# A change to a kernel

A Trainium2 kernel in raw Bass. Each change is traced through the code before it is run; then its result is given, and at the end why.

## The inputs

From the reference program:

~~~python
D_MODEL = 1024
BATCH = 1
SEQ = 1024
DEPTH = 1
DEC_BATCH = 8
DEC_SEQ = 8
PAST_LEN = 2048
PAGE_SIZE = 128
HEAD_DIM = 64
MIX_WIDTH = D_MODEL
RET_HEADS = MIX_WIDTH // 2 // HEAD_DIM
SWA_HEADS = MIX_WIDTH // 2 // HEAD_DIM
SWA_KV_HEADS = 2
SWA_GROUP = SWA_HEADS // SWA_KV_HEADS
WINDOW = 128
SWA_BLOCK = WINDOW
RET_CHUNK = 128
D_FF = ((8 * D_MODEL // 3 + 127) // 128) * 128
RET_W = RET_HEADS * HEAD_DIM
SWA_W = SWA_HEADS * HEAD_DIM
KV_W = SWA_KV_HEADS * HEAD_DIM
IN_COLS = 4 * RET_W + SWA_W + 2 * KV_W
LN_EPS = 1e-5
GN_EPS = 1e-5
DN_ALPHA = (2.0 * DEPTH) ** 0.25
DN_BETA = (8.0 * DEPTH) ** -0.25
kernel_name = "hymba_retention_swa_sink_macaron_deepnorm_step"
_drawn_inputs = setup_inputs
def setup_inputs(seed: int = 0) -> dict:
    key = jax.random.key(seed)
    ks = jax.random.split(key, 18)
    n = lambda i, shape: jax.random.normal(ks[i], shape, jnp.float32)
    return {
        "x_prompt": n(0, (BATCH, SEQ, D_MODEL)),
        "x_sample": n(1, (DEC_BATCH, DEC_SEQ, D_MODEL)),
        "state_ret": 0.5 * n(2, (DEPTH, DEC_BATCH, RET_HEADS, HEAD_DIM, HEAD_DIM)),
        "cache_swa_k": n(3, (DEPTH, DEC_BATCH, WINDOW, SWA_KV_HEADS, HEAD_DIM)),
        "cache_swa_v": n(4, (DEPTH, DEC_BATCH, WINDOW, SWA_KV_HEADS, HEAD_DIM)),
        "ln_gain": 1.0 + 0.02 * n(5, (DEPTH, 3, D_MODEL)),
        "ln_bias": 0.02 * n(6, (DEPTH, 3, D_MODEL)),
        "w_in": n(7, (DEPTH, D_MODEL, IN_COLS)) * D_MODEL ** -0.5,
        "ret_gn_w": 1.0 + 0.02 * n(8, (DEPTH, RET_W)),
        "swa_sinks": 0.5 * n(9, (DEPTH, SWA_HEADS)),
        "w_out": n(10, (DEPTH, MIX_WIDTH, D_MODEL)) * (MIX_WIDTH ** -0.5 * DN_BETA),
        "ffn1_gate": n(11, (DEPTH, D_MODEL, D_FF)) * D_MODEL ** -0.5,
        "ffn1_up": n(12, (DEPTH, D_MODEL, D_FF)) * D_MODEL ** -0.5,
        "ffn1_down": n(13, (DEPTH, D_FF, D_MODEL)) * (D_FF ** -0.5 * DN_BETA),
        "ffn2_gate": n(14, (DEPTH, D_MODEL, D_FF)) * D_MODEL ** -0.5,
        "ffn2_up": n(15, (DEPTH, D_MODEL, D_FF)) * D_MODEL ** -0.5,
        "ffn2_down": n(16, (DEPTH, D_FF, D_MODEL)) * (D_FF ** -0.5 * DN_BETA),
    }
def setup_inputs(seed=0):
    import zlib
    import numpy as np
    out = dict(_drawn_inputs(seed))
    spreads = {}
    factors = {'ret_gn_w': 8.0, 'swa_sinks': 7.676}
    for name, (base, spread) in spreads.items():
        noise = np.random.default_rng([zlib.crc32(name.encode()), seed]).standard_normal(out[name].shape)
        drawn = base * np.exp(spread * noise) if base else spread * noise
        out[name] = __import__('jax').numpy.asarray(drawn.astype(out[name].dtype))
    for name, factor in factors.items():
        out[name] = (out[name] * factor).astype(out[name].dtype)
    return out
~~~

## The kernel

This version passes the check below. Parts that the changes do not touch are left out, as marked.

~~~python
from contextlib import ExitStack
import numpy as np
import concourse.bass as bass
from concourse import mybir
F32 = mybir.dt.float32
F32R = mybir.dt.float32r
ACT = mybir.ActivationFunctionType
ALU = mybir.AluOpType
AX = mybir.AxisListType
P = 128
D_MODEL = 1024
D_FF = 2816
# ... lines 13 to 15 left out
DEC_BATCH, DEC_SEQ = 8, 8
DEC = DEC_BATCH * DEC_SEQ
TOK = SEQ + DEC
HEADS, HD = 8, 64
PAIRS = HEADS // 2
KVH = 2
GROUP = HEADS // KVH
# ... lines 23 to 28 left out
CHUNKS = [(0, 362), (362, 726), (726, TOK)]
# ... lines 30 to 51 left out
    def put(self, name, shape, dtype=F32):
        t = self.nc.alloc_sbuf_tensor_at(name, shape, dtype, offset=self.at)
        self.at += -(-int(np.prod(shape[1:])) * 4 // 32) * 32
        return t
# ... lines 56 to 60 left out
def load_stage(core, x_in, small_in, small, ones_mean, ones_head, eps, acc, xh, xl):
    sem = lambda n: core.semaphore("load_" + n)
    x_loaded = [sem(f"x_loaded{c}") for c in range(len(CHUNKS))]
    small_loaded, hi_done, lo_done, scaled, filled = map(
        sem, ("small_loaded", "hi_done", "lo_done", "scaled", "filled"))
# ... lines 66 to 84 left out
    def vector(dve):
        for c, (a, b) in enumerate(CHUNKS):
            dve.wait_ge(hi_done, c + 1)
            dve.tensor_tensor(xl[:, :, a:b], acc[:, :, a:b], xh[:, :, a:b].bitcast(F32),
                              ALU.subtract).then_inc(lo_done, 1)
            dve.wait_ge(lo_done, c + 1)
            dve.tensor_scalar(acc[:, :, a:b], acc[:, :, a:b], 2 * ALPHA, None, ALU.mult).then_inc(scaled, 1)
    return Stage(sync_x=sync_x, sync_small=sync_small, gpsimd=gpsimd, scalar=scalar, vector=vector,
                 x_ready=lo_done, acc_ready=(scaled, len(CHUNKS)))
def ffn_stage(core, tag, at, stage_at, w_in, acc, xh, xl, x_ready, x_halves, acc_ready, norm, last_norm=None,
              room=None):
# ... lines 96 to 102 left out
    stage = Layout(core.nc, stage_at).put(tag + "stage", [P, 3, D_MODEL])
    GATE, UP, DOWN = range(3)
    NC_ = len(CHUNKS)
    DOWNS = KT * NC_
    sem = lambda n: core.semaphore(tag + n)
    gate_ps, up_ps, down_ps = core.banks[0:2], core.banks[2:4], core.banks[4:8]
    staged = [sem(f"staged{j}") for j in range(3)]
# ... lines 110 to 133 left out
    def sync_early(sp):
        if room:
            sp.wait_ge(*room)
        for j in range(3):
            sp.dma_start(stage[:, j, :], w_in[0, :, j, :]).then_inc(staged[j], 16)
    def sync(sp):
        with sp.Fori(1, FT) as f:
            for j in (GATE, UP):
                sp.wait_ge(gu_split, 2 * f - 1 + j)
                sp.dma_start(stage[:, j, :], w_in[bass.ds(f, 1), :, j, :].rearrange("a p n -> (a p) n")).then_inc(staged[j], 16)
            sp.wait_ge(down_split, f)
            sp.dma_start(stage[:, DOWN, :], w_in[bass.ds(f, 1), :, DOWN, :].rearrange("a p n -> (a p) n")).then_inc(staged[DOWN], 16)
    def round_part(act, f, s, j):
        act.wait_ge(staged[j], 16 * f + 16)
        act.activation(w_hi[s][j][:, :, :].rearrange("p k n -> p (k n)"), stage[:, j, :],
# ... lines 149 to 152 left out
    def scalar(act):
# ... lines 154 to 166 left out
        def step(f, s):
# ... lines 168 to 171 left out
            for c in range(NC_):
# ... lines 173 to 191 left out
        if norm.xh is not None:
            norm.round(act, 0)
        norm.square(act, 1)
    def split(pool, f, s):
        for j, done in ((GATE, gu_split), (UP, gu_split), (DOWN, down_split)):
            pool.wait_ge(hi_done, 3 * f + j + 1)
            pool.tensor_tensor(w_lo[s][j][:, :, :].rearrange("p k n -> p (k n)"), stage[:, j, :],
# ... lines 199 to 207 left out
    def tensor(pe):
# ... lines 209 to 217 left out
        def gate_up(f, s, c, between=lambda: None):
            if isinstance(f, int) and f == 0:
                pe.wait_ge(x_ready, x_halves * (c + 1))
            pe.wait_ge(pair_free, number(f, c) + (2 if isinstance(f, int) and (f, c) == LAST[-1] else 1))
            gate_or_up(f, s, c, GATE)
            between()
            gate_or_up(f, s, c, UP)
        def down(f, s):
            pe.wait_ge(down_split, f + 1)
            n = 0
            for d in range(KT):
                for c, (a, b) in enumerate(CHUNKS):
                    if d == 0:
                        pe.wait_ge(h_lo_done, number(f, c) + 1)
                    pe.wait_ge(down_free, DOWNS * f + n + 1 + DOWNS - 4)
                    three_passes(pe, down_ps[n % 4][:, 0:b - a],
                                 (w_hi[s][DOWN][:, d, :], w_lo[s][DOWN][:, d, :]),
                                 (h_hi[s][:, a:b], h_lo[s][:, a:b]), True, True).then_inc(down_done, 1)
                    n += 1
        def last_downs(c):
            a, b = CHUNKS[c]
            pe.wait_ge(h_lo_done, max(number(A, c), number(B, c)) + 1)
            if c == 0:
                pe.wait_ge(down_split, FT)
            for d in range(KT):
                n = KT * c + d
                pe.wait_ge(down_free, DOWNS * (A + 1) + n + 1 - 4)
                for f, s in ((A, 0), (B, 1)):
                    mm = three_passes(pe, down_ps[n % 4][:, 0:b - a],
                                      (w_hi[s][DOWN][:, d, :], w_lo[s][DOWN][:, d, :]),
                                      (h_hi[s][:, a:b], h_lo[s][:, a:b]), f == A, f == B)
                mm.then_inc(down_done, 1)
        def step(f, s):
            for c in range(NC_):
# ... lines 252 to 261 stand in the diff
        down(A - 1, 1)
        gate_up(A, 0, 1)
        gate_up(B, 1, 0)
        gate_up(B, 1, 1)
        last_downs(0)
        pe.wait_ge(pair_free, 2 + number(B, 1) + 1)
        gate_up(A, 0, 2, between=lambda: norm.mean(pe, 0))
        last_downs(1)
        norm.variance(pe, 0)
        gate_up(B, 1, 2)
        norm.mean(pe, 1)
        last_downs(2)
    def vector(dve):
        def h_chunk(f, s, c):
            a, b = CHUNKS[c]
            if not (isinstance(f, int) and f == 0):
                dve.wait_ge(h_lo_done, number(f, c) - 2)
            dve.wait_ge(silu_done, number(f, c) + 1)
            dve.wait_ge(up_done, number(f, c) + 1)
            at = buffer_of(f, s, c)
            dve.tensor_tensor(h_full[:, at, 0:b - a], up_ps[pair_of(f, s, c)][:, 0:b - a],
                              silu[:, at, 0:b - a], ALU.mult).then_inc(pair_free, 1)
        def split_h(f, s, c):
            a, b = CHUNKS[c]
            dve.wait_ge(h_hi_done, number(f, c) + 1)
            dve.tensor_tensor(h_lo[s][:, a:b], h_full[:, buffer_of(f, s, c), 0:b - a],
                              h_hi[s][:, a:b].bitcast(F32), ALU.subtract).then_inc(h_lo_done, 1)
# ... lines 289 to 297 left out
        def add_down(f, ns=range(DOWNS)):
            for n in ns:
                d, (a, b) = n // NC_, CHUNKS[n % NC_]
# ... lines 301 to 304 left out
        def add_last(c, ds=range(KT)):
            a, b = CHUNKS[c]
            for d in ds:
                n = KT * c + d
                dve.wait_ge(down_free, DOWNS * A + NC_ * d + c + 1)
# ... lines 310 to 336 left out
        norm.normalise(dve, 0)
# ... lines 338 to 344 left out
        norm.normalise(dve, 1)
        norm.centre(dve, 2)
        norm.fold(dve, 2)
        norm.normalise(dve, 2)
# ... lines 349 to 352 left out
class Norm:
    def __init__(self, core, tag, scale, acc, gain, bias, ones_mean, eps, work, rstd, banks,
# ... lines 355 to 359 left out
        sem = lambda n: core.semaphore(tag + n)
        self.gathered, self.mean_done, self.centred, self.squared, self.folded, self.var_done = map(
            sem, ("gathered", "mean_done", "centred", "squared", "folded", "var_done"))
        self.std_done, self.rstd_done, self.scaled, self.affine, self.hi_done, self.lo_done = map(
            sem, ("std_done", "rstd_done", "scaled", "affine", "hi_done", "lo_done"))
        self.rescaled, self.stored = sem("rescaled"), sem("stored")
        self.x_ready = self.lo_done
# ... lines 367 to 369 left out
    def mean(self, pe, c):
        a, b = CHUNKS[c]
        pe.wait_ge(self.gathered, 3 * c + 3)
        pe.matmul(self.mean_ps[:, 0:b - a], self.ones[:, :], self.work[:, 0, a:b],
                  start=True, stop=True).then_inc(self.mean_done, 1)
    def variance(self, pe, c):
        a, b = CHUNKS[c]
        pe.wait_ge(self.folded, 3 * c + 3)
        if c:
            pe.wait_ge(self.std_done, c)
        pe.matmul(self.var_ps[:, 0:b - a], self.ones[:, :], self.work[:, 0, a:b],
                  start=True, stop=True).then_inc(self.var_done, 1)
    def add_tiles(self, dve, c, src, done):
        a, b = CHUNKS[c]
        dve.tensor_tensor(self.work[:, 0:4, a:b], src[:, 0:4, a:b], src[:, 4:8, a:b], ALU.add).then_inc(done, 1)
        for i, n in enumerate((2, 1)):
            dve.wait_ge(done, 3 * c + i + 1)
            dve.tensor_tensor(self.work[:, 0:n, a:b], self.work[:, 0:n, a:b], self.work[:, n:2 * n, a:b],
                              ALU.add).then_inc(done, 1)
    def gather(self, dve, c, acc_done):
        dve.wait_ge(*acc_done)
        if c:
            dve.wait_ge(self.centred, 2 * c)
        self.add_tiles(dve, c, self.acc, self.gathered)
    def centre(self, dve, c, halves=(0, 1)):
        a, b = CHUNKS[c]
        dve.wait_ge(self.mean_done, c + 1)
        for h in halves:
            k = self.half(h)
            dve.tensor_tensor(self.acc[:, k, a:b], self.acc[:, k, a:b],
                              self.mean_ps[:, 0:b - a].unsqueeze(1).to_broadcast([P, KT // 2, b - a]),
                              ALU.subtract).then_inc(self.centred, 1)
    def fold(self, dve, c):
# ... lines 403 to 408 stand in the diff
        dve.wait_ge(self.rstd_done, c + 1)
        dve.wait_ge(self.centred, 2 * c + 2)
        for h in range(2):
            k = self.half(h)
# ... lines 413 to 418 stand in the diff
                i = dve.tensor_scalar(self.acc[:, k, a:b], self.acc[:, k, a:b], self.gain[:, k:k + 1],
                                      self.bias[:, k:k + 1], ALU.mult, ALU.add)
            i.then_inc(self.affine, 1)
    def low_part(self, eng, c, halves=(0, 1)):
        a, b = CHUNKS[c]
        for h in halves:
            k = self.half(h)
            eng.wait_ge(self.hi_done, 2 * c + h + 1)
            if c or h:
                eng.wait_ge(self.lo_done, 2 * c + h)
            eng.tensor_tensor(self.xl[:, k, a:b], self.acc[:, k, a:b], self.xh[:, k, a:b].bitcast(F32),
                              ALU.subtract).then_inc(self.lo_done, 1)
    def finish(self, dve, c):
        a, b = CHUNKS[c]
        dve.wait_ge(self.lo_done, 2 * c + 2)
        dve.tensor_scalar(self.acc[:, :, a:b], self.acc[:, :, a:b], self.rescale, None,
                          ALU.mult).then_inc(self.rescaled, 1)
    def square(self, act, c):
        a, b = CHUNKS[c]
        for h in range(2):
            k = self.half(h)
            act.wait_ge(self.centred, 2 * c + h + 1)
            act.activation(self.work[:, k, a:b], self.acc[:, k, a:b], ACT.Square,
                           scale=self.scale).then_inc(self.squared, 1)
    def deviation(self, act, c):
        a, b = CHUNKS[c]
        act.wait_ge(self.var_done, c + 1)
        act.activation(self.rstd[:, a:b], self.var_ps[:, 0:b - a], ACT.Sqrt,
                       bias=self.eps[:, 0:1]).then_inc(self.std_done, 1)
    def round(self, act, c):
        a, b = CHUNKS[c]
        for h in range(2):
            act.wait_ge(self.affine, 2 * c + h + 1)
            k = self.half(h)
            act.activation(self.xh[:, k, a:b], self.acc[:, k, a:b], ACT.Copy).then_inc(self.hi_done, 1)
# ... lines 454 to 460 left out
def weight_buffers(m, tag):
    stage = m.put(tag + "stage", [P, 2, D_MODEL])
    w_hi = [m.put(f"{tag}w_hi{s}", [P, D_MODEL], F32R) for s in range(2)]
    w_lo = [m.put(f"{tag}w_lo{s}", [P, D_MODEL], F32R) for s in range(2)]
    return stage, w_hi, w_lo
# ... lines 466 to 475 left out
def retention_projection_stage(core, at, first_at, w_in, w_small, xh, xl, ident, q_t, k_t, gate_t, k_tok, v_tok,
                               norm, room, banks_free):
# ... lines 478 to 486 left out
    stage = first.put(tag + "stage", [P, 2, D_MODEL])
    Q, K, V, GATE = range(4)
    TILES = 4 * PAIRS
    FIRST = [(c, j) for c in range(len(CHUNKS)) for j in range(4)]
    sem = lambda n: core.semaphore(tag + n)
    proj_ps, turn_ps = core.banks[4:8], core.banks[0:3]
    staged = [sem(f"staged{s}") for s in range(2)]
    hi_done, lo_done = sem("hi_done"), sem("lo_done")
# ... lines 495 to 500 left out
    def sync_early(sp):
        for s in range(2):
            sp.dma_start(stage[:, s, :], w_in[s]).then_inc(staged[s], 16)
    def sync(sp):
        with sp.Fori(1, TILES // 2) as i:
            for s in range(2):
                sp.wait_ge(lo_done, 2 * i + s - 1)
                sp.dma_start(stage[:, s, :], w_in[bass.ds(2 * i + s, 1), :, :].rearrange("a p n -> (a p) n")).then_inc(staged[s], 16)
    def round_tile(act, t, j):
        act.wait_ge(staged[j % 2], 32 * t + 16 * (j // 2) + 16)
        act.activation(w_hi[j][:, :], stage[:, j % 2, :], ACT.Copy).then_inc(hi_done, 1)
# ... lines 512 to 514 left out
    def scalar(act):
# ... lines 516 to 546 left out
        act.wait_ge(*room)
# ... lines 548 to 551 left out
        norm.round(act, 1)
        norm.square(act, 2)
        for n, (c, j) in enumerate(FIRST):
            if n == 3:
                norm.deviation(act, 2)
            if n == 6:
                norm.round(act, 2)
# ... lines 559 to 565 left out
    def split(pool, t, j):
        pool.wait_ge(hi_done, 4 * t + j + 1)
        pool.tensor_tensor(w_lo[j][:, :], stage[:, j % 2, :], w_hi[j][:, :].bitcast(F32),
                           ALU.subtract).then_inc(lo_done, 1)
# ... lines 570 to 597 left out
    def tensor(pe):
# ... lines 599 to 604 left out
        def project(t, j):
            pe.wait_ge(lo_done, 4 * t + j + 1)
# ... lines 607 to 618 left out
        for n, (c, j) in enumerate(FIRST):
            if c == 0:
                pe.wait_ge(lo_done, j + 1)
            if n == 1:
                norm.variance(pe, 1)
            if n == 2:
                norm.mean(pe, 2)
            if n == 5:
                norm.variance(pe, 2)
# ... lines 628 to 638 left out
    def vector(dve):
        dve.sem_inc(turn_free, 3)
        dve.wait_ge(zeroed, 2)
        def step(t):
            for j in (K, V):
                for n, (u0, u1) in enumerate(TURN_BATCHES):
                    dve.wait_ge(turned, 6 + 6 * t + 3 * (j - K) + n + 1)
                    heads = bass.ds(t * P, P)
                    for u in range(u0, u1):
                        rows = P if u < BLOCKS else DEC
                        ps = turn_ps[n][0:rows, P * (u - u0):P * (u - u0) + P]
                        if j == V:
                            i = dve.tensor_copy(v_tok[0:rows, u, heads], ps)
                        else:
                            decay = (k_decay if u < BLOCKS else k_decay_dec)[0:rows, bass.ds(2 * t, 2)]
                            i = dve.tensor_tensor(
                                k_tok[0:rows, u, heads].rearrange("p (h n) -> p h n", h=2),
                                ps.rearrange("p (h n) -> p h n", h=2),
                                decay.unsqueeze(2).to_broadcast([rows, 2, HD]), ALU.mult)
                    i.then_inc(turn_free, 1)
        with dve.Fori(0, PAIRS) as t:
            step(t)
    return Stage(sync_early=sync_early, scalar_early=scalar_early, gpsimd_early=gpsimd_early,
                 gpsimd_second=gpsimd_second, weights_split=(lo_done, TILES), end=stage_at,
                 ready=[(proj_free, 4 + 3 * TILES), (k_copied, 3 + 3 * PAIRS), (turn_free, 3 + 6 * PAIRS)],
                 sync=sync, scalar=scalar, gpsimd=gpsimd, tensor=tensor, vector=vector)
def retention_stage(core, at, tables_at, tables_room, ready, tables, g_chunk, g_dec, state_in, q_t, k_t, k_tok, v_tok, state_out,
                    state_dec_out):
    tag = "rt_"
    m = Layout(core.nc, at)
    early = Layout(core.nc, tables_at)
# ... lines 670 to 681 stand in the diff
    score_ps, out_ps, kv_ps = [core.banks[4:6], core.banks[6:8]], core.banks[0:2], core.banks[2:4]
    mask_in, decay_in, tables_in, dec_in = map(sem, ("mask_in", "decay_in", "tables_in", "dec_in"))
    scored, masked, q_ready, kv_done, state_done, out_done, out_read, owned, stored, dec_state_done, \
        zeroed = map(sem, ("scored", "masked", "q_ready", "kv_done", "state_done", "out_done",
                           "out_read", "owned", "stored", "dec_state_done", "zeroed"))
    def tokens(n):
        a, b = tile_tokens(n)
        return a, b, b - a
    def head(t, h):
        return slice(HD * (2 * t + h), HD * (2 * t + h) + HD)
    def wait_ready(eng):
        for semaphore, value in ready:
            eng.wait_ge(semaphore, value)
    def sync(sp):
        sp.wait_ge(*tables_room)
        sp.dma_start(mask[:, :, :, :], tables["mask"]).then_inc(mask_in, 16)
        sp.dma_start(q_decay[:, :, :], tables["q_decay"]).then_inc(decay_in, 16)
        sp.dma_start(mask_dec[:, :, :, :], tables["mask_dec"]).then_inc(tables_in, 16)
        wait_ready(sp)
        sp.dma_start(q_decay_dec[:, :, :], tables["q_decay_dec"]).then_inc(tables_in, 16)
        sp.dma_start(own[:, :], tables["own"]).then_inc(tables_in, 16)
        sp.dma_start(state_dec[:, :, :, :], state_in).then_inc(dec_in, 16)
        sp.wait_ge(state_done, PAIRS * BLOCKS)
        sp.dma_start(state_out, state[(BLOCKS - 1) % 2][:, :, :]).then_inc(stored, 16)
        sp.wait_ge(dec_state_done, PAIRS)
        sp.dma_start(state_dec_out, state_dec[:, :, :, :]).then_inc(stored, 16)
    def gpsimd(pool):
        wait_ready(pool)
        pool.wait_ge(decay_in, 16)
        for n in range(LAST + 1):
# ... lines 712 to 717 left out
            pool.tensor_tensor(q_dec[n % 2][:, :, 0:w], q_t[:, :, a:b], decay[:, :, :],
                               ALU.mult).then_inc(q_ready, 1)
            if n >= 1:
                hd = n - 1
                pool.tensor_tensor(
                    v_own[:, hd, :, :],
                    v_tok[0:DEC, LAST, HD * hd:HD * hd + HD].unsqueeze(1).to_broadcast([DEC, DEC_BATCH, HD]),
                    own[0:DEC, :].unsqueeze(2).to_broadcast([DEC, DEC_BATCH, HD]),
                    ALU.mult).then_inc(owned, 1)
    def tensor(pe):
# ... lines 728 to 745 left out
        def output(n):
# ... lines 747 to 757 left out
            for h in range(2):
                d = slice(HD * h, HD * h + HD)
                for t in range(PAIRS):
                    mm = pe.matmul(out_ps[h][d, w * t:w * t + w], v_tok[:, n, head(t, h)],
                                   probs[n % 2][:, h, w * t:w * t + w], start=True, stop=n == 0)
                    if n == LAST:
                        for s in range(DEC_BATCH):
                            i = slice(DEC_SEQ * s, DEC_SEQ * s + DEC_SEQ)
                            mm = pe.matmul(out_ps[h][d, w * t + i.start:w * t + i.stop],
                                           state_dec[d, t, s, :], q_dec[n % 2][d, t, i],
                                           start=False, stop=s == DEC_BATCH - 1)
                    elif n >= 1:
                        mm = pe.matmul(out_ps[h][d, w * t:w * t + w], state[(n - 1) % 2][d, t, :],
                                       q_dec[n % 2][d, t, 0:w], start=False, stop=True)
# ... lines 772 to 782 left out
        for t in range(PAIRS):
# ... lines 784 to 788 left out
            for h in range(2):
                mm = pe.matmul(kv_ps[t % 2][HD * h:HD * h + HD, :], k_tok[0:DEC, LAST, head(t, h)],
                               v_own[:, 2 * t + h, :, :].rearrange("p b e -> p (b e)"), start=True, stop=True)
            mm.then_inc(kv_done, 1)
    def vector(dve):
        wait_ready(dve)
        dve.wait_ge(mask_in, 16)
        for n in range(LAST + 1):
            a, b, w = tokens(n)
            if n == LAST:
                dve.wait_ge(tables_in, 48)
                dve.wait_ge(out_done, n - 1)
                dve.memset(probs[n % 2][DEC:P, :, :], 0.0).then_inc(zeroed, 1)
            for h in range(2):
# ... lines 803 to 806 left out
                dve.tensor_tensor(probs[n % 2][0:w, h, 0:w * PAIRS], score_ps[n % 2][h][0:w, 0:w * PAIRS],
# ... lines 808 to 836 left out
    return Stage(sync=sync, gpsimd=gpsimd, tensor=tensor, vector=vector, scalar=scalar, outputs_stored=(stored, 32))
def group_norm_and_projection_stage(core, at, at_small, gn_sum, gn_spread, ones_head, eps, gn_w, o_t, gate_t,
                                    mix_hi, mix_lo, w_in, xh, xl, ident, q_t, k_t, v_tok, room):
    tag = "gp_"
    K, V = PAIRS, PAIRS + 1
    TILES = PAIRS + 2
    N = len(CHUNKS)
    small = Layout(core.nc, at_small)
    stage = small.put(tag + "stage", [P, 2, D_MODEL])
    v_turn = small.put(tag + "v_turn", [P, TOK])
    w_lo1 = small.put(tag + "w_lo1", [P, D_MODEL], F32R)
    m = Layout(core.nc, at)
    w_hi = [m.put(f"{tag}w_hi{s}", [P, D_MODEL], F32R) for s in range(2)]
    w_lo = [m.put(tag + "w_lo0", [P, D_MODEL], F32R), w_lo1]
    sum_w = m.put(tag + "sum_w", [P, PAIRS, HEADS])
    spread_w = m.put(tag + "spread_w", [HEADS, PAIRS, P])
    squares = [m.put(f"{tag}squares{i}", [P, PAIRS, CW]) for i in range(2)]
    rstd = m.put(tag + "rstd", [HEADS, CW])
    sem = lambda n: core.semaphore(tag + n)
    mean_ps, var_ps, spread_ps, ps = core.banks[0:2], core.banks[2], core.banks[3:5], core.banks[5:8]
    turn_ps = core.banks[0:2]
    tables_in, mean_done, centred, squared, var_done, std_done, rstd_done, spread_done, scaled, \
        gated, mix_hi_done, mix_lo_done = map(sem, (
            "tables_in", "mean_done", "centred", "squared", "var_done", "std_done", "rstd_done",
            "spread_done", "scaled", "gated", "mix_hi_done", "mix_lo_done"))
    staged = [sem(f"staged{s}") for s in range(2)]
    hi_done, lo_done = sem("hi_done"), sem("lo_done")
# ... lines 864 to 876 stand in the diff
            a, b = CHUNKS[c]
            for t in range(PAIRS):
                u = PAIRS * c + t
                if u >= 2:
                    pe.wait_ge(centred, u - 1)
                pe.matmul(mean_ps[u % 2][:, 0:b - a], ones_head[:, :], o_t[:, t, a:b],
                          start=True, stop=True).then_inc(mean_done, 1)
        def variance(c):
            a, b = CHUNKS[c]
            pe.wait_ge(squared, c + 1)
            if c:
                pe.wait_ge(std_done, c)
            for t in range(PAIRS):
                mm = pe.matmul(var_ps[0:HEADS, 0:b - a], sum_w[:, t, :], squares[c % 2][:, t, 0:b - a],
                               start=t == 0, stop=t == PAIRS - 1)
            mm.then_inc(var_done, 1)
        def spread(c):
            a, b = CHUNKS[c]
            pe.wait_ge(rstd_done, c + 1)
            for t in range(PAIRS):
                u = PAIRS * c + t
                if u >= 2:
                    pe.wait_ge(scaled, u - 1)
                pe.matmul(spread_ps[u % 2][:, 0:b - a], spread_w[:, t, :], rstd[:, 0:b - a],
                          start=True, stop=True).then_inc(spread_done, 1)
        def project(n):
            pe.wait_ge(lo_done, n + 1)
            for c, (a, b) in enumerate(CHUNKS):
                if n:
                    pe.wait_ge(proj_free, N * (n - 1) + c + 1)
# ... lines 907 to 911 left out
        variance(0)
# ... lines 913 to 915 left out
        variance(1)
        project(2)
        spread(1)
        variance(2)
# ... lines 920 to 923 left out
        pe.wait_ge(centred, PAIRS * N)
        pe.wait_ge(proj_free, N * TILES)
# ... lines 926 to 933 left out
    def vector(dve):
# ... lines 935 to 967 left out
        for n, (u0, u1) in enumerate(TURN_BATCHES):
            dve.wait_ge(turned, n + 1)
            for u in range(u0, u1):
                rows = P if u < BLOCKS else DEC
                i = dve.tensor_copy(v_tok[0:rows, u, :], turn_ps[n % 2][0:rows, P * (u - u0):P * (u - u0) + P])
            i.then_inc(turn_free, 1)
    def scalar(act):
        def square(c):
            a, b = CHUNKS[c]
            act.wait_ge(centred, PAIRS * c + PAIRS)
            if c >= 2:
                act.wait_ge(var_done, c - 1)
            act.activation(squares[c % 2][:, :, 0:b - a], o_t[:, :, a:b], ACT.Square).then_inc(squared, 1)
        def deviation(c):
            a, b = CHUNKS[c]
            act.wait_ge(var_done, c + 1)
            if c:
                act.wait_ge(spread_done, PAIRS * c)
            act.activation(rstd[:, 0:b - a], var_ps[0:HEADS, 0:b - a], ACT.Sqrt,
                           bias=eps[0:HEADS, 0:1]).then_inc(std_done, 1)
        def round_mix(c):
            a, b = CHUNKS[c]
            act.wait_ge(gated, PAIRS * c + PAIRS)
            act.activation(mix_hi[:, 0:PAIRS, a:b], o_t[:, :, a:b], ACT.Copy).then_inc(mix_hi_done, 1)
        def round_tile(n):
            act.wait_ge(staged[n % 2], 16 * (n // 2) + 16)
            if n >= 2:
                act.wait_ge(proj_done, N * (n - 1))
            act.activation(w_hi[n % 2][:, :], stage[:, n % 2, :], ACT.Copy).then_inc(hi_done, 1)
        def evacuate(n):
            for c, (a, b) in enumerate(CHUNKS):
# ... lines 999 to 1004 stand in the diff
        evacuate(0)
        round_tile(2)
        square(1)
        deviation(0)
        evacuate(1)
        round_tile(3)
        deviation(1)
        round_mix(0)
        square(2)
        evacuate(2)
        round_tile(K)
        deviation(2)
        round_mix(1)
        evacuate(3)
        round_tile(V)
        round_mix(2)
        evacuate(K)
        evacuate(V)
    def gpsimd(pool):
        def split_tile(n):
            pool.wait_ge(hi_done, n + 1)
            pool.tensor_tensor(w_lo[n % 2][:, :], stage[:, n % 2, :], w_hi[n % 2][:, :].bitcast(F32),
                               ALU.subtract).then_inc(lo_done, 1)
        def split_mix(c):
            a, b = CHUNKS[c]
            pool.wait_ge(mix_hi_done, c + 1)
            pool.tensor_tensor(mix_lo[:, 0:PAIRS, a:b], o_t[:, :, a:b], mix_hi[:, 0:PAIRS, a:b].bitcast(F32),
# ... lines 1032 to 1043 left out
def attention_stage(core, at, at_caches, tables, sinks, sinks_dec, caches, q_t, k_t, v_tok, ident,
# ... lines 1045 to 1052 left out
    q_rows = m.put(tag + "q_rows", [P, DEC_BATCH, GROUP, DEC_SEQ])
# ... lines 1054 to 1056 left out
    bias_dec = mc.put(tag + "bias_dec", [P, KVH, 2, P + DEC])
    k_cache = mc.put(tag + "k_cache", [P, DEC_BATCH, WINDOW])
    v_cache = mc.put(tag + "v_cache", [P, DEC_BATCH, P])
    ITEMS = [(n, h) for n in range(BLOCKS + 1) for h in range(KVH)]
    LAST = len(ITEMS)
    KEYS = P + DEC
    sem = lambda n: core.semaphore(tag + n)
    score_ps, turn_ps, out_ps = [core.banks[0:2], core.banks[2:4]], core.banks[4:6], core.banks[6:8]
    bias_in = [sem(f"bias_in{h}") for h in range(KVH)]
    tables_in, dec_in, scored, biased, maxed, topped, negated, sunk, exped, sink_exped, summed, inverted, \
        normed, turn_done, turn_read, out_done, hi_done, lo_done, stored, cached, q_ordered = map(sem, (
            "tables_in", "dec_in", "scored", "biased", "maxed", "topped", "negated", "sunk",
            "exped", "sink_exped", "summed", "inverted", "normed", "turn_done", "turn_read",
            "out_done", "hi_done", "lo_done", "stored", "cached", "q_ordered"))
# ... lines 1071 to 1087 left out
    def sync(sp):
# ... lines 1089 to 1097 left out
        for s in range(DEC_BATCH):
# ... lines 1099 to 1104 left out
        sp.wait_ge(stored, 16 * (5 + DEC_BATCH))
    def tensor(pe):
        def score(i):
# ... lines 1108 to 1111 left out
            if n == BLOCKS:
                pe.wait_ge(dec_in, 32)
                pe.wait_ge(q_ordered, GROUP)
                for s in range(DEC_BATCH):
# ... lines 1116 to 1129 left out
        def transposes(i):
# ... lines 1131 to 1135 left out
            if n == BLOCKS:
                for half in range(2):
                    pe.transpose(turn_ps[0][:, P * half:P * half + P], p[:, KEYS * half:KEYS * half + P], ident[:, :])
                for half in range(2):
                    mm = pe.transpose(turn_ps[1][0:DEC, P * half:P * half + P],
# ... lines 1141 to 1147 left out
        def output(i):
# ... lines 1149 to 1151 left out
            if i >= 2:
                pe.wait_ge(lo_done, i - 1)
# ... lines 1154 to 1176 left out
    def vector(dve):
# ... lines 1178 to 1210 left out
        def low_part(i):
# ... lines 1212 to 1214 left out
            if n == BLOCKS:
# ... lines 1216 to 1221 left out
                x.then_inc(lo_done, 1)
            else:
                dve.tensor_tensor(mix_lo[d, PAIRS:2 * PAIRS, P * n:P * n + P],
                                  out_ps[h][d, :].rearrange("p (t q) -> p t q", t=GROUP),
                                  mix_hi[d, PAIRS:2 * PAIRS, P * n:P * n + P].bitcast(F32),
                                  ALU.subtract).then_inc(lo_done, 1)
# ... lines 1228 to 1235 left out
    def scalar(act):
# ... lines 1237 to 1244 left out
        def read_turned(i):
# ... lines 1246 to 1249 left out
            for kb in range(2):
# ... lines 1251 to 1253 left out
                rows = DEC if n == BLOCKS and kb == 1 else P
# ... lines 1255 to 1299 left out
def output_projection_stage(core, at, w_out, mix_hi, mix_lo, xh, xl, acc, norm):
# ... lines 1301 to 1303 left out
    stage = m.put(tag + "stage", [P, 2, D_MODEL])
    w_hi = [m.put(f"{tag}w_hi{s}", [P, D_MODEL], F32R) for s in range(SLOTS)]
    w_lo = [m.put(f"{tag}w_lo{s}", [P, D_MODEL], F32R) for s in range(SLOTS)]
    sem = lambda n: core.semaphore(tag + n)
    BANKS = 6
    ps = core.banks[0:BANKS]
    staged = [sem(f"staged{s}") for s in range(2)]
    hi_done, lo_done = sem("hi_done"), sem("lo_done")
    proj_done = sem("proj_done")
    proj_free = sem("proj_free")
    summed = sem("summed")
    N = len(CHUNKS)
    def sync(sp):
        for s in range(2):
            sp.dma_start(stage[:, s, :], w_out[s]).then_inc(staged[s], 16)
        for n in range(2, N * KT):
            sp.wait_ge(lo_done, n - 1)
            sp.dma_start(stage[:, n % 2, :], w_out[n % KT]).then_inc(staged[n % 2], 16)
    def scalar(act):
        def round_tiles(n0, n1):
            for n in range(n0, n1):
                act.wait_ge(staged[n % 2], 16 * (n // 2) + 16)
                if n >= SLOTS:
                    act.wait_ge(proj_done, n - SLOTS + 1)
                act.activation(w_hi[n % SLOTS][:, :], stage[:, n % 2, :], ACT.Copy).then_inc(hi_done, 1)
        round_tiles(0, KT + 2)
        for c in range(1, N):
            n = KT * c
            round_tiles(n + 2, n + 5)
            norm.square(act, c - 1)
# ... lines 1334 to 1340 stand in the diff
            pool.tensor_tensor(w_lo[n % SLOTS][:, :], stage[:, n % 2, :], w_hi[n % SLOTS][:, :].bitcast(F32),
                               ALU.subtract).then_inc(lo_done, 1)
    def tensor(pe):
        def items(c, ds):
            a, b = CHUNKS[c]
            for d in ds:
                n = KT * c + d
                pe.wait_ge(lo_done, n + 1)
                pe.wait_ge(proj_free, n + 1)
                project_tile(pe, ps[n % BANKS], w_hi[n % SLOTS], w_lo[n % SLOTS], mix_hi, mix_lo, a, b).then_inc(proj_done, 1)
        items(0, range(KT))
        for c in range(1, N):
            items(c, range(0, 2))
            norm.mean(pe, c - 1)
            items(c, range(2, 5))
            norm.variance(pe, c - 1)
            items(c, range(5, KT))
    def vector(dve):
        dve.sem_inc(proj_free, BANKS)
        def sums(c, ds):
            a, b = CHUNKS[c]
            for d in ds:
                n = KT * c + d
                dve.wait_ge(proj_done, n + 1)
                dve.scalar_tensor_tensor(acc[:, d, a:b], xh[:, d, a:b].bitcast(F32), ALPHA, ps[n % BANKS][:, 0:b - a],
                                         ALU.mult, ALU.add).then_inc(proj_free, 1)
                dve.wait_ge(proj_free, BANKS + n + 1)
                dve.scalar_tensor_tensor(acc[:, d, a:b], xl[:, d, a:b].bitcast(F32), ALPHA, acc[:, d, a:b],
                                         ALU.mult, ALU.add).then_inc(summed, 1)
        sums(0, range(KT))
        for c in range(1, N):
            norm.gather(dve, c - 1, (summed, KT * c))
            sums(c, range(0, 2))
            norm.centre(dve, c - 1)
            sums(c, range(2, 4))
            norm.fold(dve, c - 1)
            if c >= 2:
# ... lines 1378 to 1386 stand in the diff
        norm.finish(dve, N - 2)
        norm.normalise(dve, N - 1)
        norm.low_part(dve, N - 1)
        norm.finish(dve, N - 1)
    return Stage(sync=sync, scalar=scalar, gpsimd=gpsimd, tensor=tensor, vector=vector,
                 products_done=(proj_done, KT * N))
SMALL = {}
for _name, _width in (("ln_gain", 3 * KT), ("ln_bias", 3 * KT), ("gn_w", PAIRS), ("g_chunk", PAIRS),
                      ("g_dec", PAIRS), ("sinks", HEADS), ("sinks_dec", KVH), ("k_decay", HEADS),
                      ("k_decay_dec", HEADS), ("ident", P)):
    _at = sum(s.stop - s.start for s in SMALL.values())
    SMALL[_name] = slice(_at, _at + _width)
SMALL_W = SMALL["ident"].stop
def decoder_layer_kernel(nc, i, o):
    with ExitStack() as ctx:
        core = Core(
            nc=nc, semaphore=lambda name: ctx.enter_context(nc.semaphore(name)),
            banks=[ctx.enter_context(nc.psum_tensor(f"bank{n}", [P, 512], F32)) for n in range(8)])
        decoder_layer(core, i, o)
def one_stage_block(nc, stage):
    with nc.Block() as block:
        block.sync(stage.sync)
        block.tensor(stage.tensor)
        block.vector(stage.vector)
        block.scalar(stage.scalar)
        block.gpsimd(stage.gpsimd)
def decoder_layer(core, i, o):
# ... lines 1414 to 1434 left out
    ret_k_tok = m.put("ret_k_tok", [P, TOKEN_TILES, HEADS * HD])
    ret_v_tok = m.put("ret_v_tok", [P, TOKEN_TILES, HEADS * HD])
# ... lines 1437 to 1509 left out
    one_stage_block(nc, group_norm_and_projection_stage(
        core, att_end, mix_lo_att_at, i["gn_sum"], i["gn_spread"], ones_head, eps, part("gn_w"), ret_q, ret_gate,
        mix_hi, mix_lo, i["w_att"], xh, xl, ident, att_q, att_k, att_v_tok, retention.outputs_stored))
    one_stage_block(nc, attention_stage(core, att_end, mixer_at, i, part("sinks"), part("sinks_dec"),
                                        {"k": i["k_cache"], "v": i["v_cache"]}, att_q, att_k, att_v_tok, ident,
                                        mix_hi, mix_lo, o))
    norm2 = Norm(core, "n2_", 1.0, acc, gain(1), shift(1), ones_mean, eps, norm_work, norm_rstd,
                 core.banks[6:8], xh, xl, rescale=2 * ALPHA)
    out_proj = output_projection_stage(core, mix_end, i["w_out"], mix_hi, mix_lo, xh, xl, acc, norm2)
    norm3 = Norm(core, "n3_", 0.5, acc, gain(2), shift(2), ones_mean, eps, norm_work, norm_rstd,
                 (core.banks[1], core.banks[3]), y_out=o["y"])
    ffn2 = ffn_stage(core, "f2_", free, stage_at, i["ffn2"], acc, xh, xl, norm2.x_ready, 2, norm2.acc_ready,
                     norm3, norm2, room=out_proj.products_done)
    with nc.Block() as block:
        @block.sync
        def _(sp):
            out_proj.sync(sp)
            ffn2.sync_early(sp)
            ffn2.sync(sp)
            norm3.store(sp)
        @block.gpsimd
        def _(pool):
            out_proj.gpsimd(pool)
            ffn2.gpsimd_early(pool)
            ffn2.gpsimd(pool)
            norm3.gather(pool, 1, ffn2.second_ready)
        @block.scalar
# ... lines 1537 to 1542 stand in the diff
            ffn2.scalar(act)
            norm3.deviation(act, 1)
            norm3.square(act, 2)
            norm3.deviation(act, 2)
        @block.vector
        def _(dve):
            out_proj.vector(dve)
            ffn2.vector(dve)
# ... lines 1551 to 1557 stand in the diff
            norm3.variance(pe, 2)
def shape_constants():
    head = np.arange(HEADS, dtype=np.float64)
    log_g = np.log1p(-np.exp2(-5.0 - head))
    halves = lambda t: np.repeat(t.reshape(PAIRS, 2).T, HD, axis=0)
    idx = np.arange(P)
    tok = np.arange(DEC)
    seq, pos = tok // DEC_SEQ, tok % DEC_SEQ
    def decay_mask(dist, valid):
        e = np.where(valid[None], np.exp(np.where(valid, dist, 0)[None] * log_g[:, None, None]), 0.0) * QSCALE
        return e.reshape(PAIRS, 2, *dist.shape).transpose(2, 1, 0, 3)
    def rows(a):
        out = np.zeros((P, *a.shape[1:]))
        out[:a.shape[0]] = a
        return out
    dist = idx[None, :] - idx[:, None]
    dist_dec = pos[None, :] - pos[:, None]
    same = seq[None, :] == seq[:, None]
    slopes = np.exp2(-8.0 / HEADS * np.arange(1, HEADS + 1))
    back = idx[:, None] + P - np.arange(2 * P)[None, :]
    bias = np.where((back >= 0) & (back <= WINDOW), -slopes.reshape(KVH, GROUP, 1, 1) * back, MASKED)
    s4, t4, i8 = (v.reshape(-1) for v in np.meshgrid(np.arange(4), np.arange(GROUP), np.arange(DEC_SEQ), indexing="ij"))
    cached = i8[:, None] + WINDOW - np.arange(WINDOW)[None, :]
    bias_dec = np.empty((P, KVH, 2, P + DEC))
    for h in range(KVH):
        for half in range(2):
            sl = slopes[GROUP * h + t4][:, None]
# ... lines 1585 to 1588 left out
    gn_sum = np.zeros((P, PAIRS, HEADS))
    gn_spread = np.zeros((HEADS, PAIRS, P))
# ... lines 1591 to 1603 left out
    tables = {
# ... lines 1605 to 1608 left out
        "own": rows((seq[:, None] == np.arange(DEC_BATCH)[None, :]).astype(np.float64)),
# ... lines 1610 to 1616 left out
def kernel(x_prompt, x_sample, state_ret, cache_swa_k, cache_swa_v, ln_gain, ln_bias, w_in, ret_gn_w,
# ... lines 1618 to 1629 left out
    x = np.concatenate([arr(x_prompt)[0], arr(x_sample).reshape(DEC, D_MODEL)], axis=0)
    w = arr(w_in)[0]
    R = HEADS * HD
# ... lines 1633 to 1639 left out
    small = {
# ... lines 1641 to 1643 left out
        "sinks": np.broadcast_to(sinks, (P, HEADS)), "sinks_dec": sinks_dec,
    }
    ins = {
# ... lines 1647 to 1653 left out
        "state": arr(state_ret)[0].reshape(DEC_BATCH, PAIRS, 2, HD, HD).transpose(2, 3, 1, 0, 4)
                 .reshape(P, PAIRS, DEC_BATCH, HD),
        "k_cache": arr(cache_swa_k)[0].transpose(2, 3, 0, 1).reshape(P, DEC_BATCH, WINDOW),
        "v_cache": arr(cache_swa_v)[0].transpose(1, 0, 2, 3).reshape(WINDOW, DEC_BATCH, P),
        **tables,
    }
    outs = {
        "y": (P, KT, TOK),
        "state_prompt": (P, PAIRS, HD),
        "state_dec": (P, PAIRS, DEC_BATCH, HD),
        "k_prompt": (P, WINDOW), "v_prompt": (WINDOW, P),
        "k_dec": (P, DEC_BATCH, WINDOW), "v_dec": (DEC_BATCH, WINDOW, P),
# ... lines 1666 to 1675 left out
    state_d = got["state_dec"].reshape(2, HD, PAIRS, DEC_BATCH, HD).transpose(3, 2, 0, 1, 4)
    k_p = got["k_prompt"].reshape(KVH, HD, WINDOW).transpose(2, 0, 1)
    k_d = got["k_dec"].reshape(KVH, HD, DEC_BATCH, WINDOW).transpose(2, 3, 0, 1)
    return (
        y[:SEQ].reshape(1, SEQ, D_MODEL), y[SEQ:].reshape(DEC_BATCH, DEC_SEQ, D_MODEL),
        state_p.reshape(1, 1, HEADS, HD, HD), k_p.reshape(1, 1, WINDOW, KVH, HD),
        got["v_prompt"].reshape(1, 1, WINDOW, KVH, HD),
        state_d.reshape(1, DEC_BATCH, HEADS, HD, HD), k_d.reshape(1, DEC_BATCH, WINDOW, KVH, HD),
        got["v_dec"].reshape(1, DEC_BATCH, WINDOW, KVH, HD),
    )
~~~

## The check

Each version is built for the chip and then run in the instruction-level simulator with its race detector on. The run must end, and the outputs must be finite and agree with the reference within bounds. A version can fail by a data race, a semaphore race, a deadlock, NaN or inf, wrong values, a read of memory that it has not written, or a refusal by the build. The simulator fills memory that was never written with NaN and refuses most reads of bytes that still belong to an earlier tile.

## Change 1, to the kernel above

~~~diff
--- before.py
+++ after.py
@@ -252,10 +252,10 @@
                 gate_up(f, s, c)
             down(f - 1, 1 - s)
         pe.sem_inc(pair_free, 2)
+        if last_norm:
+            last_norm.mean(pe, NC_ - 1)
         gate_up(0, 0, 0)
-        gate_up(0, 0, 1)
-        if last_norm:
-            last_norm.variance(pe, NC_ - 1)
+        gate_up(0, 0, 1, between=lambda: last_norm and last_norm.variance(pe, NC_ - 1))
         gate_up(0, 0, 2)
         tiles(pe, step)
         gate_up(A, 0, 0)
@@ -403,6 +403,9 @@
         dve.wait_ge(self.squared, 2 * c + 2)
         self.add_tiles(dve, c, self.work, self.folded)
     def normalise(self, dve, c):
+        self.divide(dve, c)
+        self.apply_gain(dve, c)
+    def divide(self, dve, c):
         a, b = CHUNKS[c]
         dve.wait_ge(self.std_done, c + 1)
         dve.reciprocal(self.rstd[:, a:b], self.rstd[:, a:b]).then_inc(self.rstd_done, 1)
@@ -413,6 +416,8 @@
             dve.scalar_tensor_tensor(self.acc[:, k, a:b], self.acc[:, k, a:b], self.scale,
                                      self.rstd[:, a:b].unsqueeze(1).to_broadcast([P, KT // 2, b - a]),
                                      ALU.mult, ALU.mult).then_inc(self.scaled, 1)
+    def apply_gain(self, dve, c):
+        a, b = CHUNKS[c]
         for h in range(2):
             dve.wait_ge(self.scaled, 2 * c + h + 1)
             for k in range(KT // 2 * h, KT // 2 * h + KT // 2):
@@ -670,12 +675,12 @@
     mask = early.put(tag + "mask", [P, 2, PAIRS, P])
     q_decay = early.put(tag + "q_decay", [P, PAIRS, P])
     mask_dec = early.put(tag + "mask_dec", [P, 2, PAIRS, DEC])
+    v_own = m.put(tag + "v_own", [DEC, HEADS, DEC_BATCH, HD])
+    q_dec = [m.put(f"{tag}q_dec{i}", [P, PAIRS, P]) for i in range(2)]
+    probs = [m.put(f"{tag}probs{i}", [P, 2, PAIRS * P]) for i in range(2)]
     q_decay_dec = m.put(tag + "q_decay_dec", [P, PAIRS, DEC])
     own = m.put(tag + "own", [P, DEC_BATCH])
     state_dec = m.put(tag + "state_dec", [P, PAIRS, DEC_BATCH, HD])
-    v_own = m.put(tag + "v_own", [DEC, HEADS, DEC_BATCH, HD])
-    q_dec = [m.put(f"{tag}q_dec{i}", [P, PAIRS, P]) for i in range(2)]
-    probs = [m.put(f"{tag}probs{i}", [P, 2, PAIRS * P]) for i in range(2)]
     state = [m.put(f"{tag}state{i}", [P, PAIRS, HD]) for i in range(2)]
     LAST = BLOCKS
     sem = lambda n: core.semaphore(tag + n)
@@ -864,13 +869,13 @@
     proj_done, proj_free = sem("proj_done"), sem("proj_free")
     turned, turn_free, zeroed = sem("turned"), sem("turn_free"), sem("zeroed")
     def sync(sp):
+        for s in range(2):
+            sp.dma_start(stage[:, s, :], w_in[s]).then_inc(staged[s], 16)
         sp.wait_ge(*room)
-        sp.dma_start(stage[:, 0, :], w_in[0]).then_inc(staged[0], 16)
         sp.dma_start(sum_w[:, :, :], gn_sum).then_inc(tables_in, 16)
         sp.dma_start(spread_w[:, :, :], gn_spread).then_inc(tables_in, 16)
-        for n in range(1, TILES):
-            if n >= 2:
-                sp.wait_ge(lo_done, n - 1)
+        for n in range(2, TILES):
+            sp.wait_ge(lo_done, n - 1)
             sp.dma_start(stage[:, n % 2, :], w_in[n]).then_inc(staged[n % 2], 16)
     def tensor(pe):
         def means(c):
@@ -999,6 +1004,7 @@
                 act.wait_ge(proj_done, N * n + c + 1)
                 out = q_t[:, n, a:b] if n < PAIRS else k_t[:, a:b] if n == K else v_turn[:, a:b]
                 act.activation(out, ps[c][:, 0:b - a], ACT.Copy).then_inc(proj_free, 1)
+        act.wait_ge(*room)
         round_tile(0)
         round_tile(1)
         square(0)
@@ -1334,7 +1340,8 @@
             round_tiles(n + 5, n + 7)
             norm.deviation(act, c - 1)
             round_tiles(n + 7, min(n + 10, KT * N))
-            norm.round(act, c - 1)
+            if c + 1 < N:
+                norm.round(act, c - 1)
     def gpsimd(pool):
         for n in range(N * KT):
             pool.wait_ge(hi_done, n + 1)
@@ -1378,9 +1385,12 @@
                 norm.low_part(dve, c - 2)
                 norm.finish(dve, c - 2)
             sums(c, range(4, 6))
-            norm.normalise(dve, c - 1)
+            norm.divide(dve, c - 1)
             sums(c, range(6, KT))
+            if c + 1 < N:
+                norm.apply_gain(dve, c - 1)
         norm.gather(dve, N - 1, (summed, KT * N))
+        norm.apply_gain(dve, N - 2)
         norm.centre(dve, N - 1)
         norm.low_part(dve, N - 2)
         norm.fold(dve, N - 1)
@@ -1537,6 +1547,7 @@
         def _(act):
             out_proj.scalar(act)
             ffn2.scalar_early(act)
+            norm2.round(act, 1)
             norm2.square(act, 2)
             norm2.deviation(act, 2)
             norm2.round(act, 2)
@@ -1551,7 +1562,6 @@
         @block.tensor
         def _(pe):
             out_proj.tensor(pe)
-            norm2.mean(pe, 2)
             ffn2.tensor(pe)
             norm3.variance(pe, 1)
             norm3.mean(pe, 2)
~~~

### Trace

1. Inventory, in diff order.
 - `tensor(pe)` of the FFN: `last_norm.mean(pe, 2)` now stands after `pe.sem_inc(pair_free, 2)`, and `variance(pe, 2)` moves between the GATE and UP halves of `gate_up(0, 0, 1)`. Banks 0 to 3 and 6 to 7 are touched.
 - `Norm.normalise` splits into `divide` (rstd, acc, `scaled`) and `apply_gain` (acc, `affine`).
 - Retention layout: `v_own`, `q_dec` and `probs` go ahead of `q_decay_dec`, `own` and `state_dec`.
 - `gp_` sync: both `stage` slots load before `room`; the loop starts at 2.
 - `gp_` scalar: `act.wait_ge(*room)` before `round_tile(0)`.
 - Output projection scalar: no `round` for c=2.
 - Output projection vector: `apply_gain(1)` moves after `gather(2)`.
 - Last block: `norm2.round(act, 1)` follows `ffn2.scalar_early`; the old `norm2.mean(pe, 2)` is removed.

2. Split of `normalise`. `divide` keeps the reciprocal, the waits on `rstd_done` and `centred`, and the h loop ending in `scaled`. `apply_gain` defines its own `a, b` and waits `scaled >= 2c+h+1`. The undivided callers get the same instructions in the same order. No name is lost.

3. How often does each chunk of norm2 get its gain? At c=1, `divide(0)`, then `c + 1 < N` is 2 < 3, so `apply_gain(0)`. At c=2, `divide(1)` and no gain in the loop; after `gather(2)` comes `apply_gain(1)`. Chunk 2 uses `normalise(dve, N - 1)`. So `affine` goes 2, 4, 6 in chunk order, all from VectorE. Each chunk gets it exactly once.

4. Is `low_part(0)` still served? It stands in the c=2 pass and waits `hi_done >= 1, 2`. ScalarE at c=1 still runs `round(act, 0)`, waiting `affine` 1 and 2 from `apply_gain(0)`, which VectorE issues at the end of its c=1 pass. PE feeds that pass through `proj_done`, and ScalarE has issued `round_tiles` up to tile 17 before that round. Sums of c=1 need tiles 8 to 15 only, so no cycle.

5. ScalarE at c=2 (n=16): tiles 18 to 20, `square(1)`, tiles 21 and 22, `deviation(1)`, tile 23, then out. Next come `scalar_early`, `round(1)`, `square(2)`, `deviation(2)`, `round(2)`. Could `scalar_early` wait on something that now needs `round(1)`? Its body is partly left out, but `staged[j]` comes from `sync_early` after `room` = `(proj_done, 24)`. Those 24 products need tile 23, `proj_free` and `deviation(1)`'s output through `std_done` only for later work; none needs `round(1)`. Before the change `square(2)` already followed `scalar_early`.

6. VectorE tail: `gather(2)` waits `summed` 24 and `centred` 4; `apply_gain(1)` waits `scaled` 3, 4; `centre(2)` waits `mean_done` 3; `low_part(1)` waits `hi_done` 3, 4; `fold(2)` waits `squared` 6. PE issues `mean(2)` on `gathered` 9, which `gather(2)` gives. ScalarE's `round(1)` gets `affine` 3, 4, then `square(2)` gets `centred` 5, 6. `low_part(1)` precedes `fold(2)`, and ScalarE also rounds before it squares. The chain is acyclic. Column ranges 362:726 and 726:1088 are disjoint, so `apply_gain(1)` does not meet `gather(2)`.

7. PE side: could `gate_up(0, 0, 0)` write bank 0 or 2 while the projection sums still read them? Tiles 18 to 23 use banks 0 to 5. `x_ready >= 2` is met early by `low_part(0)`, and `pair_free` 2 comes from PE itself, so neither protects bank 2. `mean(2)` still precedes it and waits `gathered >= 9`, reached after `summed` 24, hence after all bank reads. This closes on `pe.wait_ge(self.gathered, 3 * c + 3)`.

8. `gate_up(0, 0, 1)` waits `x_ready >= 4`, from `low_part(1)`; then GATE into bank 1, then `variance(2)` waiting `folded` 9 and `std_done` 2, then UP into bank 3. Does VectorE or ScalarE need UP of (0,1) before `folded` 9? VectorE runs `ffn2.vector` only after `norm.finish(dve, N - 1)`, and ScalarE runs `ffn2.scalar` after `round(2)`; both reach these without UP. PE blocks in no cycle. Variance goes to norm2's second bank, 7, outside the gate and up banks, so no accumulation group is cut. `down_ps` covers banks 4 to 7, but `gate_up(0, 0, 2)` needs `pair_free` 3, given by VectorE after the whole of norm2, so bank 6 and 7 reads are over by then.

9. The first FFN with no `last_norm`: the mean is under `if last_norm`, and the lambda `last_norm and ...` evaluates to None harmlessly. Moving `sem_inc(pair_free, 2)` ahead of the mean alters no other increment: VectorE's first `pair_free` needs `up_done` 1, after it on PE.

10. Retention layout in bytes per partition. `v_own` 8·8·64·4 = 16384; two `q_dec` 2048 each, to 20480; two `probs` 4096 each, to 28672; `q_decay_dec` 1024, to 29696; `own` 32, to 29728; `state_dec` 8192, to 37920. The sum before `state` is unchanged, so `state` keeps its place and nothing grows. DMA loads of `q_decay_dec`, `own` and `state_dec` follow `wait_ready(sp)`; `q_dec` and `v_own` follow `wait_ready(pool)`, `probs` follows `wait_ready(dve)`. `ready` has the final `proj_free`, `k_copied` and `turn_free`, so the swapped ranges have the same gate.

11. Early `gp_` loads. Stores of `state[1]` and `state_dec` may be in flight when the block starts; `room` = `stored` 32 covers them. Does the 8192-byte `stage` at `mix_lo_att_at` overlap their sources? Both bases are in left-out lines. In the new order the first 28672 bytes of the retention layout are only compute scratch, no DMA source; before, `state_dec` lay at 1056 to 9248. A stage based anywhere from the retention base up to 20480 beyond it is clear of the stores. The printed lines show no overlap. Engine accesses to scratch ended with the retention block.

12. Which writes lost their gate when `staged` stopped implying `room`? ScalarE's `w_hi`, `squares` and `rstd` now follow `act.wait_ge(*room)` in program order. GpSimd's `w_lo` waits `hi_done`, thus room. `sum_w` and `spread_w` remain after `sp.wait_ge(*room)`. `v_turn`, `q_t` and `k_t` come from `evacuate`, after it too. An early memset behind `zeroed` is left out; moving `state_dec` might expose it to such a write, which the printed lines cannot decide.

13. Counts: slot 0 and slot 1 each get 16; tile 2 waits `lo_done` 1, tile 3 waits 2, tile 5 waits 4. `round_tile(5)` waits `staged[1]` 48, the third load. `lo_done` n-1 implies the earlier load of that slot was consumed. `stored` 32 is the full total of two DMAs, which the Trainium skill's DMA page requires for landed data, so the new wait is unambiguous.

14. Weighing. Norm reordering is acyclic, and PSUM reuse is held by `gathered` 9. The riskiest new access is the `stage` DMA ahead of `room`; the layout swap takes `state_dec` out of the leading bytes and `act.wait_ge(*room)` guards the rest, with the base addresses unseen. The forecast is a pass, with a DMA race as the residual risk.

Verdict before the run: it passes the check (chance of passing: 86 in 100).

### Result

The version passed the check.

## Why change 1 passed

A near version failed with a data race:

~~~text
RaceCondition: Single-core race (core 0)
WRITE(gp_spread_w_4566) without proper synchronization with prior op READ(rt_state_dec_106) that updates rt_stored to 32, but this WRITE only waited on rt_stored >= 0. Both are SDMA packets (numbered per (queue, engine) ring, over the whole run, in the order their producers registered them): prior is packets on HWDGE queue of SP (qSPDynamicHW) engines 0,1,2,3,4,5,6,7,8,9,10,11,12,13,14,15 (#93 on engine 0); current is packets on HWDGE queue of SP (qSPDynamicHW) engines 0,1,2,3,4,5,6,7 (#96 on engine 0): the two DMAs spray these bytes over their engines differently (or the simulator does not kn [cut]
[cut]
~~~

From that version to this one:

~~~diff
--- before.py
+++ after.py
@@ -870,10 +870,11 @@
     turned, turn_free, zeroed = sem("turned"), sem("turn_free"), sem("zeroed")
     def sync(sp):
-        sp.dma_start(stage[:, 0, :], w_in[0]).then_inc(staged[0], 16)
+        for s in range(2):
+            sp.dma_start(stage[:, s, :], w_in[s]).then_inc(staged[s], 16)
+        sp.wait_ge(*room)
         sp.dma_start(sum_w[:, :, :], gn_sum).then_inc(tables_in, 16)
         sp.dma_start(spread_w[:, :, :], gn_spread).then_inc(tables_in, 16)
-        for n in range(1, TILES):
-            if n >= 2:
-                sp.wait_ge(lo_done, n - 1)
+        for n in range(2, TILES):
+            sp.wait_ge(lo_done, n - 1)
             sp.dma_start(stage[:, n % 2, :], w_in[n]).then_inc(staged[n % 2], 16)
     def tensor(pe):
~~~

The riskiest edit lets `stage` loads start before retention's output stores have finished reading SBUF. The loads whose destinations may lie over those sources must still wait. In `sync`, `sp.wait_ge(*room)` stands before the `sum_w` and `spread_w` DMAs, and `room` is `(stored, 32)`, the full count of the two output stores. `act.wait_ge(*room)` does the same for `w_hi`, `squares` and `rstd`, and through `hi_done` for `w_lo`.

The near version has no `sp.wait_ge(*room)` in `sync`. Its message names that hazard: a write of `gp_spread_w` against a read of `rt_state_dec` by a store that raises `rt_stored` to 32, while the write "only waited on rt_stored >= 0". Both run on SP's own queue, and queue order does not order them; the Trainium skill's DMA page says to wait on the earlier DMA's completion semaphore.

Both `stage` slots load before the wait in the passing version. The bases are not printed, so their being clear of the store sources is not shown here. In the layout, `state_dec` now lies at 29728 to 37920 bytes from the retention base, behind 28672 bytes of compute scratch that no store reads.

On a chip. No chip run of this version is shown, and a pass in the simulator leaves that open.

The trace in hindsight. The forecast was right. Steps 11 to 13 decided it: `sum_w` and `spread_w` stay behind `sp.wait_ge(*room)`, ScalarE has its own wait, and 32 is the full total. Recounted: 28672, 29728 and 37920 bytes, `staged[1]` 48, `gathered` 9 and `folded` 9 all hold. Step 11 on the `stage` base, step 12 on the left-out memset behind `zeroed`, step 5 on `scalar_early`, and step 8 on the variance bank rested on unprinted lines. The pass settles the memset doubt for the simulator only.

To carry over. When a load is hoisted above a wait that guards reuse of SBUF still read by earlier output stores, check each remaining DMA into that region for its own wait on the stores' full count, since sharing SP's queue does not order them when the two DMAs spray these bytes over their engines differently. Check the engine writes that had relied on the hoisted load's semaphore in the same way.
